# A change to a kernel

A Trainium2 kernel in raw Bass. Each change is traced through the code before it is run; then its result is given, and at the end why.

## The inputs

From the reference program:

~~~python
D_MODEL = 1024
BATCH = 1
SEQ = 256
DEPTH = 1
D_MIX = D_MODEL
HG_WIDTH = D_MIX // 2
HG_DK = 128
HG_DV = 128
HG_HEADS = HG_WIDTH // HG_DV
HG_CHUNK = 64
NSA_WIDTH = D_MIX - HG_WIDTH
NSA_DH = 64
NSA_HEADS = NSA_WIDTH // NSA_DH
NSA_KV_HEADS = 2
NSA_GROUP = NSA_HEADS // NSA_KV_HEADS
CMP_LEN = 32
CMP_STRIDE = 16
SLC_LEN = 64
SLC_TOPK = 16
WIN = 512
Q_BLOCK = 128
PLE_DIM = 256
PEER_HEADS = 8
PEER_NKEYS = 128
PEER_N = PEER_NKEYS * PEER_NKEYS
PEER_DKEY = 256
PEER_TOPK = 16
PEER_TOKEN_BLOCK = 128
EPS = 1e-6
KV_WIDTH = NSA_KV_HEADS * NSA_DH
SPLIT_SIZES = (HG_WIDTH, HG_WIDTH, HG_WIDTH, HG_WIDTH, NSA_WIDTH,
               KV_WIDTH, KV_WIDTH, KV_WIDTH, KV_WIDTH, KV_WIDTH, KV_WIDTH, 3 * NSA_HEADS)
SPLIT_POINTS = tuple(int(v) for v in np.cumsum(SPLIT_SIZES)[:-1])
D_IN = int(sum(SPLIT_SIZES))
DEPTH_2 = 2
GRID_W = 64
CTX_LEN = 256
N_MIXERS = 4
HEAD_DIM = 64
ROPE_THETA = 10000.0
NA_HEADS = 16
NA_WIN_H = 8
NA_WIN_W = 16
GQA_HEADS = 16
SWA_HEADS = 16
def setup_inputs(seed=0):
    out = dict(first_inputs(seed))
    for name, value in second_inputs(seed + 1).items():
        if name != "x":
            out[name + "_2"] = value
    return out
def setup_inputs(seed=0):
    import zlib
    import numpy as np
    out = dict(_drawn_inputs(seed))
    spreads = {}
    factors = {'hg_lb_logits': 5.987,
     'hg_out_norm': 4.235,
     'nsa_q_norm': 3.884,
     'nsa_k_norm': 4.191,
     'cmp_pe': 2.918,
     'nsa_out_norm': 3.095,
     'ffn_norm': 2.823,
     'ple_gate_norm': 8.0,
     'ada_b_2': 3.045,
     'norm_mix_2': 8.0,
     'norm_ffn_2': 8.0,
     'norm_final_2': 2.718,
     'na_rpb_2': 8.0,
     'gqa_q_gain_2': 8.0,
     'gqa_k_gain_2': 8.0}
    for name, (base, spread) in spreads.items():
        noise = np.random.default_rng([zlib.crc32(name.encode()), seed]).standard_normal(out[name].shape)
        drawn = base * np.exp(spread * noise) if base else spread * noise
        out[name] = __import__('jax').numpy.asarray(drawn.astype(out[name].dtype))
    for name, factor in factors.items():
        out[name] = (out[name] * factor).astype(out[name].dtype)
    return out
~~~

## The kernel

This version passes the check below. Parts that the changes do not touch are left out, as marked.

~~~python
from contextlib import ExitStack
import numpy as np
import concourse.bass as bass
from concourse import mybir
F32 = mybir.dt.float32
F32R = mybir.dt.float32r
I32 = mybir.dt.int32
BF16 = mybir.dt.bfloat16
U32 = mybir.dt.uint32
ACT = mybir.ActivationFunctionType
ALU = mybir.AluOpType
AX = mybir.AxisListType
P = 128
D = 1024
C = D // P
# ... lines 16 to 40 left out
TT = T + TC
# ... lines 42 to 115 left out
    def at(self, n):
        return self.base + n
    def advance(self, n):
        self.base += n
def build(nc, dr):
    ctx = ExitStack()
    with ctx:
        def sem(name):
            return ctx.enter_context(nc.semaphore(name))
# ... lines 125 to 139 left out
        eps = ctx.enter_context(nc.sbuf_tensor("eps", [P, 1], F32))
        idle = ctx.enter_context(nc.sbuf_tensor("idle", [P, 1], F32))
        mod = ctx.enter_context(nc.sbuf_tensor("mod", [P, LAYERS, N_MOD * C, 2], F32))
# ... lines 143 to 154 left out
        piece_used, raw_used = sem("piece_used"), sem("raw_used")
        x_loaded = [sem(f"x_loaded{i}") for i in range(C // 2)]
        vec_loaded, kon_loaded, mix_loaded, start_set = sem("vec_loaded"), sem("kon_loaded"), sem("mix_loaded"), sem("start_set")
        act_evacuated = signal("act_evacuated")
# ... lines 159 to 227 left out
        def loads(sp, upto):
            for g in range(next_load[0], min(upto, n_pieces)):
# ... lines 230 to 235 left out
                src, w, _, _ = pieces[g]
                sp.dma_start(raw[:, g % RAW, 0:w], src).then_inc(raw_loaded[g % RAW], 16)
# ... lines 238 to 246 left out
        def split_lo(dve, g):
            _, w, _, n = pieces[g]
            dve.wait_ge(hi_done, n + 1)
            dve.tensor_tensor(wlo[:, n % SPLIT, 0:w], raw[:, g % RAW, 0:w], whi[:, n % SPLIT, 0:w].bitcast(F32),
                              ALU.subtract).then_inc(lo_done, 1)
# ... lines 252 to 257 left out
        class Parted:
            def __init__(self, src, parts, chunks, after=0, loaded=None):
                self.src, self.parts, self.chunks, self.after, self.loaded = src, parts, chunks, after, loaded
                self.parted, self.lead = plain_parted, None
            def buffers(self, own):
                pass
            def act(self, act, before):
                if self.loaded:
                    act.wait_ge(self.loaded, 16)
                for c in range(self.chunks):
                    before(c)
                    act.activation(self.parts[0][:, c, :], self.src[:, c, :], ACT.Copy).then_inc(plain_rounded.h, 1)
            def pe(self, pe):
                pass
            def dve(self, dve, before):
                for c in range(self.chunks):
                    before(c)
                    dve.wait_ge(plain_rounded.h, plain_rounded.at(self.after + c + 1))
                    dve.tensor_tensor(self.parts[1][:, c, :], self.src[:, c, :], self.parts[0][:, c, :].bitcast(F32),
                                      ALU.subtract).then_inc(plain_parted.h, 1)
# ... lines 278 to 280 left out
        class Norm:
            def __init__(self, src, n, gain, shift=None, segs=1, parts=None, dst=None, logs=False, early=False, side=0, lead=None, space=None,
                         passes=None):
                self.src, self.n, self.gain, self.shift, self.segs = src, n, gain, shift, segs
                self.parts, self.x, self.logs, self.early = parts, dst, logs, early
                self.root_done, self.rstd_done, self.scaled, self.rounded, self.parted = norm_signals[side]
                self.lead, self.space = lead, space
                self.passes = passes or [tuple(range(segs))]
                self.bank = 4 if lead else 0
            def buffers(self, own):
                def ob(name, shape):
                    return own.enter_context(nc.sbuf_tensor(numbered(name), shape, F32))
                if self.space is not None:
                    self.root, self.rstd = self.space
                else:
                    self.rstd = ob("rstd", [P, self.n])
                    self.root = self.rstd if self.logs else ob("root", [P, self.n])
                if self.x is None:
# ... lines 299 to 301 left out
            def segment(self, s):
                w = self.n // self.segs
                return slice(s * w, s * w + w)
            def load_table(self, act):
                act.activation(idle[:, :], eps[:, :], ACT.Ln if self.logs else ACT.Sqrt)
            def squares(self, act, a, b, by=dve_evacuated, wide=1):
                for c in range(a, b, wide):
                    act.wait_ge(by.h, by.at(c + wide))
                    act.activation(self.x[:, c:c + wide, :], self.src[:, c:c + wide, :], ACT.Square).then_inc(early_squares.h, wide)
            def pool(self, pool, upto, wide=1):
                x = self.x if wide == 1 else self.x.rearrange("p (c w) t -> p c (w t)", w=wide)
                for c in range(1, upto + 1):
# ... lines 314 to 316 left out
                    pool.tensor_tensor(x[:, 0, :], x[:, 0, :], x[:, c, :], ALU.add).then_inc(folded.h, 1)
# ... lines 318 to 330 left out
            def inverse(self, act):
                act.activation(self.root[:, :], ps[:, self.bank, 0:self.n], ACT.Ln if self.logs else ACT.Sqrt,
                               bias=eps[:, :], scale=1.0 / D).then_inc(self.root_done.h, 1)
                if self.logs:
                    act.wait_ge(self.root_done.h, self.root_done.at(1))
                    act.activation(self.rstd[:, :], self.root[:, :], ACT.Exp, scale=-0.5).then_inc(self.rstd_done.h, 1)
            def round(self, act, a, b, before=None, turn=0):
                for c in range(a, b):
                    if before:
                        before(c)
                    act.wait_ge(self.scaled.h, self.scaled.at(turn * C + c + 1))
                    for s in self.passes[turn]:
                        t = self.segment(s)
                        kind, add = (ACT.Copy, {}) if self.shift is None else (ACT.Identity, {"bias": self.shift(c, s)})
                        ins = act.activation(self.parts[0][:, c, t], self.x[:, c, t], kind, **add)
                    ins.then_inc(self.rounded.h, 1)
            def invert(self, dve):
                if not self.logs:
                    dve.wait_ge(self.root_done.h, self.root_done.at(1))
                    dve.reciprocal(self.rstd[:, :], self.root[:, :]).then_inc(self.rstd_done.h, 1)
                dve.wait_ge(self.rstd_done.h, self.rstd_done.at(1))
# ... lines 352 to 375 stand in the diff
                if not self.early:
                    for i in range(C // 2):
                        act.wait_ge(x_loaded[i], 16)
                        act.activation(self.x[:, 2 * i, :], self.src[:, 2 * i, :], ACT.Square).then_inc(squares_done.h, 1)
                    act.wait_ge(start_set, 2)
                    self.load_table(act)
                    act.wait_ge(sums_done.h, sums_done.at(1))
                self.inverse(act)
                if self.parts:
                    self.round(act, 0, C, before)
            def pe(self, pe):
                if self.early:
# ... lines 388 to 393 left out
            def dve(self, dve, before):
# ... lines 395 to 397 left out
                if not self.early:
                    dve.memset(self.ones[:, :], 1.0).then_inc(start_set, 1)
                    dve.memset(eps[:, :], EPS).then_inc(start_set, 1)
                    for i in range(C // 2):
                        one, two = 2 * i, 2 * i + 1
                        dve.wait_ge(x_loaded[i], 16)
                        dve.tensor_tensor(x[:, two, :], self.src[:, two, :], self.src[:, two, :], ALU.mult).then_inc(dve_squares.h, 1)
                        dve.wait_ge(squares_done.h, squares_done.at(i + 1))
                        dve.wait_ge(dve_squares.h, dve_squares.at(i + 1))
                        dve.tensor_tensor(x[:, two, :], x[:, two, :], x[:, one, :], ALU.add).then_inc(pairs_done.h, 1)
                    dve.wait_ge(vec_loaded, 16)
                self.invert(dve)
                self.scale(dve, 0, C, before)
            def end(self):
                turns = len(self.passes)
                for s, n in ((self.root_done, 1), (self.rstd_done, 1), (self.scaled, turns * C)):
                    s.advance(n)
                if self.lead and self.lead.shifts is not None:
# ... lines 416 to 419 left out
                if self.parts:
                    self.rounded.advance(turns * C)
                    self.parted.advance(turns * C)
        class Lead:
            def __init__(self, first, parts, second, shifts=None, sums_at=3, made=None):
                self.first, self.parts, self.shifts, self.sums_at, self.made = first, parts, shifts, sums_at, made
# ... lines 426 to 429 left out
            def act_shift(self, act):
                if self.shifts is not None:
                    if self.made:
                        act.wait_ge(*self.made)
                    for s in range(self.shifts.shape[2]):
                        ins = act.activation(self.parts[0][:, :, s, T:T + 2], self.shifts[:, :, s:s + 1].broadcast_to([P, C, 2]), ACT.Copy)
                    ins.then_inc(lead_rounded.h, 1)
            def dve_shift(self, dve):
                if self.shifts is not None:
# ... lines 439 to 441 left out
                    for s in range(self.shifts.shape[2]):
                        ins = dve.tensor_tensor(self.parts[1][:, :, s, T:T + 2], self.shifts[:, :, s:s + 1].broadcast_to([P, C, 2]),
                                                self.parts[0][:, :, s, T:T + 2].bitcast(F32), ALU.subtract)
                    ins.then_inc(lead_parted.h, 1)
            def upto(self, c):
                return c + 1 + (self.shifts is not None)
            def act(self, act, norm, a, b, by):
                for c in range(a, b):
                    act.wait_ge(by.h, by.at(c + 1))
                    for s in range(norm.segs):
                        ins = act.activation(self.parts[0][:, c, s, 0:T], norm.src[:, c, norm.segment(s)], ACT.Copy, scale=norm.gain(c, s))
                    ins.then_inc(lead_rounded.h, 1)
            def dve(self, dve, norm, a, b):
                for c in range(a, b):
                    dve.wait_ge(lead_rounded.h, lead_rounded.at(self.upto(c)))
                    for s in range(norm.segs):
                        ins = dve.scalar_tensor_tensor(out=self.parts[1][:, c, s, 0:T], in0=norm.src[:, c, norm.segment(s)], scalar=norm.gain(c, s),
                                                       in1=self.parts[0][:, c, s, 0:T].bitcast(F32), op0=ALU.mult, op1=ALU.subtract)
                    ins.then_inc(lead_parted.h, 1)
            def pe(self, pe, norm, folds):
                n = T if self.shifts is None else T + 2
                for c in range(C):
# ... lines 464 to 469 left out
                    for j in range(2):
                        w = c % 4 * 2 * P + j * P
                        for s in range(norm.segs):
                            mm = products(pe, ps[:, norm.segs * j + s, 0:n], [y[:, at % SPLIT, w:w + P] for y in (whi, wlo)],
                                          [y[:, c, s, 0:n] for y in self.parts], c == 0, c == C - 1)
                    if c % 4 == 3:
                        mm.then_inc(piece_used, 1)
                for c in range(C):
# ... lines 478 to 480 left out
                    pe.wait_ge(norm.parted.h, norm.parted.at(c + 1))
                    for j in range(2):
                        w = c % 4 * 2 * P + j * P
                        place, columns, share = self.second(j)
                        mm = products(pe, place, [y[:, at % SPLIT, w:w + P] for y in (whi, wlo)], [y[:, c, columns] for y in norm.parts],
# ... lines 486 to 498 left out
            def dve_end(self, dve, norm):
# ... lines 500 to 505 left out
                norm.scale(dve, 0, C, lambda c: split_lo(dve, at[c]) if c in at else None)
            def finish(self, dve, norm, j):
                if self.shifts is not None:
# ... lines 509 to 511 left out
                    dve.tensor_tensor(place, place, norm.rstd[:, :].rearrange("p (s t) -> p s t", t=T), ALU.mult).then_inc(lead_scaled.h, 1)
            def out(self, act, norm, j, dst, kind):
                act.wait_ge(lead_scaled.h, lead_scaled.at(2 * j + 2))
                for s, place in enumerate(self.places(norm, j)):
                    ins = act.activation(dst[:, s * T:s * T + T], place, kind, bias=lead_bias[:, j, s:s + 1])
                return ins
            def out_low(self, dve, norm, j, low, high):
                for s, place in enumerate(self.places(norm, j)):
                    t = slice(s * T, s * T + T)
                    ins = dve.scalar_tensor_tensor(out=low[:, t], in0=place, scalar=lead_bias[:, j, s:s + 1], in1=high[:, t].bitcast(F32),
                                                   op0=ALU.add, op1=ALU.subtract)
                return ins
            def end(self):
                n = C + (self.shifts is not None)
# ... lines 526 to 532 left out
        def product_stage(first, x, tiles, before=None, sync=None, then=None, last=None, packed=False, woven=None, banks=None, free=None,
# ... lines 534 to 536 left out
            for n_pc, per, width, jobs in tiles:
                outs = []
                for j in jobs:
                    a_n += j[3] is not None
# ... lines 541 to 565 left out
            with ExitStack() as own, nc.Block() as block:
# ... lines 567 to 576 left out
                def _(pe):
# ... lines 578 to 593 left out
                    for t, (n_pc, per, width, jobs) in enumerate(tiles):
# ... lines 595 to 597 left out
                        if freed(t) >= 0:
                            a_out, d_out = spans[freed(t)][1][-1]
                            if a_out:
                                pe.wait_ge(act_evacuated.h, act_evacuated.at(a_out))
                            if d_out:
                                pe.wait_ge(dve_evacuated.h, dve_evacuated.at(d_out))
                        for w in range(g0, g0 + n_pc - (END if t == LAST else 0)):
                            n, wp = parts_of(w, per, width)
                            pe.wait_ge(lo_done, n + 1)
                            for i in range(per):
                                c = (w - g0) * per + i
                                if before and not lead and t == 0:
                                    pe.wait_ge(before.parted.h, before.parted.at(c + 1))
                                if lead and len(before.passes) > 1 and t == LAST:
                                    pe.wait_ge(before.parted.h, before.parted.at(C + c + 1))
# ... lines 613 to 619 left out
                    if then:
# ... lines 621 to 623 left out
                        if a_out:
                            pe.wait_ge(act_evacuated.h, act_evacuated.at(a_out))
# ... lines 626 to 643 left out
                def _(act):
                    def take_out(t):
# ... lines 646 to 649 left out
                        if lead and t == 0:
                            for j, job in enumerate(tiles[t][3]):
                                if job[3] is not None:
                                    job[3](act, j).then_inc(act_evacuated.h, 1)
                            return
                        act.wait_ge(piece_used, pieces[ids[g0 + tiles[t][0] - 1]][3] + 1)
                        for j, job in enumerate(tiles[t][3]):
                            if job[3] is not None:
                                job[3](act, filled(t, j)).then_inc(act_evacuated.h, 1)
# ... lines 659 to 777 left out
        def parted(high, low, scale=1.0):
            return (lambda act, place: act.activation(high, place, ACT.Copy, scale=scale),
                    lambda dve, place: dve.scalar_tensor_tensor(out=low, in0=place, scalar=scale, in1=high.bitcast(F32), op0=ALU.mult, op1=ALU.subtract))
        def copied(n, dst, scale=None):
# ... lines 782 to 787 left out
        class AdaLot:
# ... lines 789 to 813 left out
            def out_act(self, act):
                a, b = self.a, self.b
                act.wait_ge(ada_turned, b)
                for t in range(a, b):
                    to = mod[:, :, :, :].rearrange("p l j s -> p (l j s)")[:, 32 * t:32 * t + 32].rearrange("p (q j s) -> p q j s", q=4, j=4)
                    got = ps[:, self.banks[2], 32 * (t - a):32 * (t - a) + 32].rearrange("p (j q s) -> p q j s", j=4, q=4)
                    ins = act.activation(to, got, ACT.Copy)
                ins.then_inc(ada_out.h, 1)
        mixer = ctx.enter_context(ExitStack())
        def mb(name, shape):
            return mixer.enter_context(nc.sbuf_tensor(name, shape, F32))
# ... lines 825 to 868 left out
        class Woven:
# ... lines 870 to 955 left out
            def dve(self, dve, w):
# ... lines 957 to 992 left out
                if w == 19:
                    dve.wait_ge(act_evacuated.h, act_evacuated.at(4))
                    dve.wait_ge(oml_done, 1)
                    for h in range(HG_HEADS):
                        ins = dve.tensor_scalar(sig[:, h, :], sig[:, h, :], oml[:, h:h + 1], lb[:, h:h + 1], ALU.mult, ALU.add)
# ... lines 998 to 1051 left out
        with ExitStack() as own, nc.Block() as block:
            def ob(name, shape):
                return own.enter_context(nc.sbuf_tensor(name, shape, F32))
# ... lines 1055 to 1066 left out
            S = ob("S", [P, 3, 512])
# ... lines 1068 to 1212 left out
            def _(dve):
                def hg(i):
# ... lines 1215 to 1223 left out
                    if i in (4, 5):
# ... lines 1225 to 1227 left out
                        for h in range(HG_HEADS):
                            end = n * HG_CHUNK + HG_CHUNK - 1
                            o = slice(h * P, h * P + P)
                            ins = dve.scalar_tensor_tensor(out=S[:, n, o], in0=S[:, n - 1, o], scalar=G[:, h, end:end + 1], in1=ps[:, 6 + n % 2, o],
# ... lines 1232 to 1284 left out
                for i in range(NS + 4):
                    if i < NS:
# ... lines 1287 to 1290 left out
                        for half in range(2):
                            slope = float(2.0 ** (-8.0 * (c + NSA_G * half + 1) / NSA_HEADS))
                            ins = dve.scalar_tensor_tensor(out=sc[:, i % 2, half, :].rearrange("p (a t) -> p a t", a=2),
# ... lines 1294 to 1301 left out
                    if 0 <= i - 1 < NS:
# ... lines 1303 to 1311 left out
                        for half in range(2):
                            ins = dve.tensor_scalar(pr[:, u % 3, half, 0:T], pr[:, u % 3, half, 0:T], coef[:, u % 3, 2 * half:2 * half + 1], None, ALU.mult)
# ... lines 1314 to 1323 left out
            def _(act):
# ... lines 1325 to 1332 left out
                for i in range(NS + 3):
# ... lines 1334 to 1351 left out
                    if 0 <= i - 1 < NS:
                        u = i - 1
                        act.wait_ge(nsa_link, 3 * u + 3)
                        for half in range(2):
                            ins = act.activation(pr[:, u % 3, half, T:2 * T], pr[:, u % 3, half, T:2 * T], ACT.Copy, scale=coef[:, u % 3, 2 * half + 1:2 * half + 2])
# ... lines 1357 to 1379 left out
        keys_right.enter_context(nc.sbuf_tensor("right_spacer", [P, 16], F32, side="right"))
        xH = [keys_right.enter_context(nc.sbuf_tensor(n, [P, C, T], F32R, side="right")) for n in ("xT_hi", "xT_lo")]
        def xs(name, shape):
            return x_space.enter_context(nc.sbuf_tensor(name, shape, F32, side="right"))
# ... lines 1384 to 1389 left out
        product_stage(at_wout, aH, wide_tiles(C, T, add_to_tokens), before=Parted(mixT, aH, C), then=ffn_norm)
        mixer.close()
        peer = ctx.enter_context(ExitStack())
        gbuf = peer.enter_context(nc.sbuf_tensor("gated", [P, PK_KEYS, T], F32))
        keys_space = peer.enter_context(ExitStack())
        def pb(name, shape, dt=F32):
            return keys_space.enter_context(nc.sbuf_tensor(name, shape, dt))
# ... lines 1397 to 1445 left out
        with nc.Block() as block:
# ... lines 1447 to 1503 left out
            def _(act):
# ... lines 1505 to 1509 left out
                def weigh(r):
                    act.wait_ge(hot, r + 1)
                    for q in range(BATCH):
                        t = BATCH * r + q
                        ins = act.activation(ohs[:, r % 2, 1, q, :], ohs[:, r % 2, 1, q, :], ACT.Copy, scale=wT[:, t:t + 1])
                    ins.then_inc(hot_weighted, 1)
                for i in range(GROUPS):
# ... lines 1517 to 1523 left out
                    if e:
                        ins = act.activation(place[:, 0:e], place[:, 0:e], ACT.Gelu_apprx_tanh)
                    if e < T:
                        ins = act.activation(gbuf[:, i, e:T], place[:, e:T], ACT.Gelu_apprx_tanh)
# ... lines 1528 to 1670 left out
        def right(name, shape, dt=F32):
            return tokens.enter_context(nc.sbuf_tensor(name, shape, dt, side="right"))
# ... lines 1673 to 1780 left out
        lead_bias = ctx.enter_context(nc.sbuf_tensor("lead_bias", [P, 2, 2], F32))
        ctx.enter_context(nc.sbuf_tensor("wide_spacer", [P, 112], F32))
# ... lines 1783 to 1789 left out
        def mix_norm(i, parts, made=None):
# ... lines 1791 to 1800 left out
        def lead_space(own, name, segs, spacer=True):
            if spacer:
                own.enter_context(nc.sbuf_tensor(name + "_spacer", [P, 8], F32))
            return [own.enter_context(nc.sbuf_tensor(f"{name}_{n}", [P, C, segs, LEAD_ROW], F32R)) for n in ("hi", "lo")]
        def finish_modulations(dve):
# ... lines 1806 to 1808 left out
            for i in range(LAYERS):
                for g, name, at in ((gs1, "mix2", C), (gs2, "ffn2", 4 * C)):
                    ins = dve.scalar_tensor_tensor(out=g[:, i, :, :], in0=mod[:, i, at:at + C, :], scalar=1.0,
                                                   in1=v(name, i * C, C).unsqueeze(2).broadcast_to([P, C, 2]), op0=ALU.add, op1=ALU.mult)
            ins.then_inc(mod_step, 1)
        with ExitStack() as own:
            def ob(name, shape, dt=F32):
                return own.enter_context(nc.sbuf_tensor(name, shape, dt))
# ... lines 1817 to 1836 left out
            def gated(n):
                def add(dve, place):
# ... lines 1839 to 1856 left out
        def attention(steps, name, on_dve, bias_loaded=None, load_bias=None, scale_of=None):
            N, PER = len(steps), 4
            BLOCKS = N // PER
            with ExitStack() as own, nc.Block() as block:
# ... lines 1861 to 1892 left out
                def _(pe):
# ... lines 1894 to 1906 left out
                    for i in range(N + 3):
                        if i < N:
# ... lines 1909 to 1911 left out
                            passes = ((0, 0), (0, 1), (1, 0))[:2 * len(q[0]) - 1]
# ... lines 1913 to 1967 left out
                                    dve.tensor_copy(pT[:, u % 2, 512 * t:512 * t + 512], ps[:, turn_bank(("turn", u, t)), :]).then_inc(dve_turned_out.h, 1)
# ... lines 1969 to 1999 left out
                def _(act):
                    for i in range(N + 5):
# ... lines 2002 to 2013 left out
                        if i < N:
# ... lines 2015 to 2020 left out
                            for half in range(2):
                                act.activation(pr[:, i % 3, half * 512:half * 512 + nk(i)], scores(i)[:, half, :], ACT.Exp, bias=nm[:, i % 3, half:half + 1],
                                               scale=scale_of(i)[:, half:half + 1] if scale_of else 1.0,
# ... lines 2024 to 2030 left out
        def add_gated(i, n, at, w):
            def go(dve, place):
                for s in range(w // T):
                    o = h2[:, n, s * T:s * T + T]
                    ins = dve.scalar_tensor_tensor(out=o, in0=place[:, s * T:s * T + T], scalar=mod[:, i, at + n, s:s + 1], in1=o, op0=ALU.mult, op1=ALU.add)
                return ins
            return None, go
        class Final(Norm):
# ... lines 2039 to 2047 left out
            def tail_act(self, act):
                self.load_table(act)
                for c in range(C):
                    self.squares(act, c, c + 1, added)
                    if c % 2 == 0:
                        act.activation(self.weighted_of(c), self.src[:, c, :], ACT.Copy, scale=self.gain(c, 0)).then_inc(self.weighted_act.h, 1)
                act.wait_ge(early_sums.h, early_sums.at(1))
                act.activation(self.small[:, 0, :], ps[:, 4:4 + TB, 0], ACT.Sqrt,
                               bias=eps[:, :], scale=1.0 / D).then_inc(self.root_done.h, 1)
                act.wait_ge(self.turned.h, self.turned.at(2))
                act.wait_ge(self.rstd_done.h, self.rstd_done.at(1))
                for half in range(2):
                    o = slice(half * 512, half * 512 + 512)
                    act.activation(self.out[:, o], ps[:, half, :], ACT.Copy, scale=self.small[:, 1, 0:1]).then_inc(self.rows_act.h, 1)
            def tail_dve(self, dve, c):
                if c % 2:
                    dve.wait_ge(added.h, added.at(c + 1))
                    dve.tensor_scalar(self.weighted_of(c), self.src[:, c, :], self.gain(c, 0), None, ALU.mult).then_inc(self.weighted_dve.h, 1)
# ... lines 2066 to 2073 left out
            def turn(self, pe, c):
                done = self.weighted_dve if c % 2 else self.weighted_act
                pe.wait_ge(done.h, done.at(c // 2 + 1))
                for b in range(TB):
                    at = c * T + b * P
                    mm = pe.transpose(ps[:, 2 * b + c // 4, c % 4 * P:c % 4 * P + P], self.weighted[:, at:at + P], k("ident"))
                return mm
            def tail_pe(self, pe, folds):
# ... lines 2082 to 2094 left out
                self.turn(pe, C - 1).then_inc(self.turned.h, 1)
# ... lines 2096 to 2102 left out
        def feed_forward(i, w, norm, then):
            parts = norm.parts
# ... lines 2105 to 2107 left out
            with ExitStack() as own, nc.Block() as block:
                if w == T:
                    own.enter_context(nc.sbuf_tensor("hid_spacer", [P, 8], F32))
# ... lines 2111 to 2124 left out
                def _(pe):
# ... lines 2126 to 2129 left out
                    for half in range(2):
                        if half == 1:
                            pe.wait_ge(act_evacuated.h, act_evacuated.at(2))
# ... lines 2133 to 2140 left out
                    for t in range(2, TILES):
                        pe.wait_ge(act_evacuated.h, act_evacuated.at(4 * (t - 2) + 4))
                        pe.wait_ge(dve_evacuated.h, dve_evacuated.at(4 * (t - 2) + 4))
                        for g in range(g1 + 4 * t, g1 + 4 * t + 4):
                            wp = weights(g)
                            for c in (2 * (g - g1 - 4 * t), 2 * (g - g1 - 4 * t) + 1):
                                for j in range(4):
                                    at = c % 2 * 512 + j * P
                                    mm = products(pe, bank(t, j), [y[:, at:at + P] for y in wp], [y[:, c, :] for y in parts], c == 0, c == C - 1)
                            mm.then_inc(piece_used, 1)
                    order = [*ODD, *EVEN] if TILES % 2 else [*EVEN, *ODD]
                    for f in range(FC - 2):
                        wp = weights(g2 + f)
                        for n in order:
                            if f == 0 and n in (order[0], order[4]):
                                t = TILES - 2 if n == order[0] else TILES - 1
                                pe.wait_ge(act_evacuated.h, act_evacuated.at(4 * t + 2))
# ... lines 2158 to 2178 left out
                def _(act):
                    def take_out(t):
                        act.wait_ge(piece_used, pieces[g1 + 4 * t + 3][3] + 1)
                        for j in range(2):
                            if t == 0:
                                lead.out(act, norm, j, tmp[:, j, :], ACT.Silu).then_inc(act_evacuated.h, 1)
                            else:
                                act.activation(tmp[:, (2 * t + j) % 4, :], bank(t, j), ACT.Silu).then_inc(act_evacuated.h, 1)
                        for j in range(2):
                            act.wait_ge(dve_evacuated.h, dve_evacuated.at(4 * t + j + 1))
                            act.activation(hid[0][:, 2 * t + j, :], tmp[:, (2 * t + j) % 4, :], ACT.Copy).then_inc(act_evacuated.h, 1)
# ... lines 2190 to 2208 left out
                def _(dve):
                    def take_out(t):
                        dve.wait_ge(piece_used, pieces[g1 + 4 * t + 3][3] + 1)
                        for j in range(2):
                            x = tmp[:, (2 * t + j) % 4, :]
                            dve.wait_ge(act_evacuated.h, act_evacuated.at(4 * t + j + 1))
                            dve.tensor_tensor(x, bank(t, 2 + j), x, ALU.mult).then_inc(dve_evacuated.h, 1)
                        for j in range(2):
                            f = 2 * t + j
                            dve.wait_ge(act_evacuated.h, act_evacuated.at(4 * t + j + 3))
                            dve.tensor_tensor(hid[1][:, f, :], tmp[:, f % 4, :], hid[0][:, f, :].bitcast(F32), ALU.subtract).then_inc(dve_evacuated.h, 1)
# ... lines 2220 to 2248 left out
            for sig, n in ((act_evacuated, 4 * TILES), (dve_evacuated, 4 * TILES), (added, C), (column_done, C - 1)):
# ... lines 2250 to 2253 left out
        with ExitStack() as own:
            def ob(name, shape):
                return own.enter_context(nc.sbuf_tensor(name, shape, F32))
# ... lines 2257 to 2267 left out
            product_stage(at_qkv[0], x2H,
                          split_tiles(C, TT, lead_key, lambda n: parted(*(x[:, n, :] for x in kH)))
                          + wide_tiles(C, TT, lambda n: parted(*(x[:, n, :] for x in qH), DH ** -0.5))
# ... lines 2271 to 2288 left out
        mix1_norm = feed_forward(0, TT, ffn0_norm, in_hid)
        with ExitStack() as own:
            def ob(name, shape):
                return own.enter_context(nc.sbuf_tensor(name, shape, F32))
# ... lines 2293 to 2295 left out
            rope_loaded = sem("rope_loaded")
            gq_squared, gq_sum, gq_log, gq_rstd, gq_normed = (sem(n) for n in ("gq_squared", "gq_sum", "gq_log", "gq_rstd", "gq_normed"))
            swap_done, cos_done, rope_step = (sem(n) for n in ("swap_done", "cos_done", "rope_step"))
            groups = [(kT[:, c, :], kT[:, c:c + 1, 0:T], "gqa_k") for c in range(2)]
            groups += [(qT[:, c:c + 2, :].rearrange("p c t -> p (c t)"), qT[:, c:c + 2, :], "gqa_q") for c in range(0, C, 2)]
            sq, rstd, rot, cosine = (ob(n, [P, w, 512]) for n, w in (("gqa_squares", 6), ("gqa_rstd", 2), ("rot", 2), ("cosine", 2)))
            swap_q, row_log, row_rstd = ob("swap_q", [P, P]), ob("row_log", [P, TB * HEADS]), ob("row_rstd", [P, TB * HEADS])
            ORDER = (2, 3, 0, 1, 4, 5)
            rows_summed, rows_logged, gained = again(hg_scored, TB), again(hg_turned, TB), again(hg_copied, TB)
            def load_rope(sp):
                sp.dma_start(rope[:, :, :].rearrange("p a t -> p (a t)"), dr["rope_consts"][:, 0:2 * T]).then_inc(rope_loaded, 16)
                sp.dma_start(swap[:, :], dr["rope_consts"][:, 2 * T:]).then_inc(rope_loaded, 16)
            def columns(x, n):
# ... lines 2309 to 2315 stand in the diff
                        pe.wait_ge(act_evacuated.h, act_evacuated.at(2))
# ... lines 2317 to 2323 stand in the diff
                        for b in range(TB):
                            for c in range(C):
                                at = 2 * (C * b + c)
# ... lines 2327 to 2332 stand in the diff
                    pe.wait_ge(gained.h, gained.at(1))
                    if n < 2:
                        pe.wait_ge(gq_normed, n + 1)
                    else:
                        pe.wait_ge(act_evacuated.h, act_evacuated.at(n + 1))
                    if m >= 2:
                        pe.wait_ge(rope_step, 2 * m - 3)
                    pe.matmul(columns(ps[:, 2:4, :], n), (swap if n < 2 else swap_q)[:, :], groups[n][1], start=True, stop=True).then_inc(swap_done, 1)
# ... lines 2341 to 2350 stand in the diff
                    if w == 11:
                        act.wait_ge(rows_summed.h, rows_summed.at(1))
                        act.activation(row_log[:, :], ps[:, 0, 0:TB * HEADS], ACT.Ln, bias=eps[:, :], scale=1.0 / DH).then_inc(rows_logged.h, 1)
                        act.wait_ge(rows_logged.h, rows_logged.at(1))
                        act.activation(row_rstd[:, :], row_log[:, :], ACT.Exp, scale=-0.5)
                def dve(self, dve, w):
# ... lines 2357 to 2375 stand in the diff
                        dve.wait_ge(rope_step, 2 * m - 2)
                        dve.wait_ge(gq_normed, n + 1)
                        dve.tensor_tensor(columns(cosine, n), groups[n][1], table(0, n), ALU.mult).then_inc(cos_done, 1)
                    else:
                        dve.wait_ge(act_evacuated.h, act_evacuated.at(n + 1))
                        if m >= 2:
                            dve.wait_ge(rope_step, 2 * m - 2)
                        dve.scalar_tensor_tensor(out=columns(cosine, n), in0=groups[n][1], scalar=v("gqa_q"), in1=table(0, n), op0=ALU.mult,
                                                 op1=ALU.mult).then_inc(cos_done, 1)
                def turn(self, dve, n):
                    m = ORDER.index(n)
                    dve.wait_ge(swap_done, m + 1)
                    dve.tensor_tensor(columns(rot, n), columns(ps[:, 2:4, :], n), table(1, n), ALU.mult).then_inc(rope_step, 1)
                    dve.wait_ge(rope_step, 2 * m + 1)
                    dve.wait_ge(cos_done, m + 1)
                    dve.tensor_tensor(groups[n][1], columns(rot, n), columns(cosine, n), ALU.add).then_inc(rope_step, 1)
# ... lines 2392 to 2398 left out
            def lead_keys(n):
                def go(act, j):
                    mix1_norm.lead.out(act, mix1_norm, j, sq[:, n, :], ACT.Square).then_inc(gq_squared, 1)
                    return mix1_norm.lead.out(act, mix1_norm, j, groups[n][0], ACT.Identity)
# ... lines 2403 to 2405 left out
            product_stage(at_qkv[1], x2H, [
# ... lines 2407 to 2410 left out
                (2, 4, 256, [first("tall", slice(0, 256), 0), ("tall", slice(0, 256), P, lambda act, place: act.activation(two_blocks(0), place, ACT.Copy), None),
                             first("tall", slice(0, 256), 2 * P), ("tall", slice(0, 256), 3 * P, None, lambda dve, place: dve.tensor_copy(two_blocks(2), place))])],
                          before=mix1_norm, sync=load_rope, packed=True, woven=Rope(), banks=[0, 4, 5, 6, 4], free={2: -1, 3: -1, 4: 2})
# ... lines 2414 to 2510 left out
~~~

## The check

Each version is built for the chip and then run in the instruction-level simulator with its race detector on. The run must end, and the outputs must be finite and agree with the reference within bounds. A version can fail by a data race, a semaphore race, a deadlock, NaN or inf, wrong values, a read of memory that it has not written, or a refusal by the build. The simulator fills memory that was never written with NaN and refuses most reads of bytes that still belong to an earlier tile.

## Change 1, to the kernel above

~~~diff
--- before.py
+++ after.py
@@ -352,24 +352,28 @@
             def scale(self, dve, a, b, before=None, turn=0):
                 for c in range(a, b + 1):
                     if c < b:
-                        for s in self.passes[turn]:
-                            t = self.segment(s)
-                            ins = dve.scalar_tensor_tensor(out=self.x[:, c, t], in0=self.src[:, c, t], scalar=self.gain(c, s), in1=self.rstd[:, t],
-                                                           op0=ALU.mult, op1=ALU.mult)
-                        ins.then_inc(self.scaled.h, 1)
+                        self.scale_chunk(dve, c, turn)
                     if self.parts and c > a:
                         if before:
                             before(c - 1)
-                        dve.wait_ge(self.rounded.h, self.rounded.at(turn * C + c))
-                        for s in self.passes[turn]:
-                            t = self.segment(s)
-                            low, high = self.parts[1][:, c - 1, t], self.parts[0][:, c - 1, t].bitcast(F32)
-                            if self.shift is None:
-                                ins = dve.tensor_tensor(low, self.x[:, c - 1, t], high, ALU.subtract)
-                            else:
-                                ins = dve.scalar_tensor_tensor(out=low, in0=self.x[:, c - 1, t], scalar=self.shift(c - 1, s), in1=high,
-                                                               op0=ALU.add, op1=ALU.subtract)
-                        ins.then_inc(self.parted.h, 1)
+                        self.low_chunk(dve, c - 1, turn)
+            def scale_chunk(self, dve, c, turn):
+                for s in self.passes[turn]:
+                    t = self.segment(s)
+                    ins = dve.scalar_tensor_tensor(out=self.x[:, c, t], in0=self.src[:, c, t], scalar=self.gain(c, s), in1=self.rstd[:, t],
+                                                   op0=ALU.mult, op1=ALU.mult)
+                ins.then_inc(self.scaled.h, 1)
+            def low_chunk(self, dve, c, turn):
+                dve.wait_ge(self.rounded.h, self.rounded.at(turn * C + c + 1))
+                for s in self.passes[turn]:
+                    t = self.segment(s)
+                    low, high = self.parts[1][:, c, t], self.parts[0][:, c, t].bitcast(F32)
+                    if self.shift is None:
+                        ins = dve.tensor_tensor(low, self.x[:, c, t], high, ALU.subtract)
+                    else:
+                        ins = dve.scalar_tensor_tensor(out=low, in0=self.x[:, c, t], scalar=self.shift(c, s), in1=high,
+                                                       op0=ALU.add, op1=ALU.subtract)
+                ins.then_inc(self.parted.h, 1)
             def act(self, act, before):
                 if self.lead:
                     return
@@ -2309,7 +2313,7 @@
                 return x[:, ORDER.index(n) % 2, 0:groups[n][1].shape[1] * T].rearrange("p (c t) -> p c t", t=T)
             def table(j, n):
                 return rope[:, j:j + 1, :].broadcast_to([P, groups[n][1].shape[1], T])
-            CONTEXT_AT = {5: (0,), 6: (1, 2), 7: (3, 4), 8: (5, 6), 9: (7,)}
+            CONTEXT_AT = {5: (0, 1), 6: (2, 3), 7: (4, 5), 8: (6, 7)}
             class Rope:
                 def pe(self, pe, w):
                     if w == 5:
@@ -2317,7 +2321,7 @@
                         for n in range(2):
                             pe.wait_ge(gq_squared, n + 1)
                             pe.matmul(ps[:, n, :], k("ones64"), sq[:, n, :], start=True, stop=True).then_inc(gq_sum, 1)
-                    for n in {6: (2,), 8: (3,), 9: (0, 1), 10: (4, 5)}.get(w, ()):
+                    for n in {8: (2,), 9: (3,), 10: (0, 1)}.get(w, ()):
                         self.swapped(pe, n)
                     if w == 10:
                         pe.wait_ge(gq_log, 1)
@@ -2327,6 +2331,8 @@
                                 mm = pe.matmul(ps[:, 0, at:at + 2], sq[:, 2 + c // 2, c % 2 * T + b * P:c % 2 * T + b * P + P],
                                                k("ones64", 0, P).rearrange("p (h n) -> p h n", h=2)[:, :, 0], start=True, stop=True)
                         mm.then_inc(rows_summed.h, 1)
+                        self.swapped(pe, 4)
+                        self.swapped(pe, 5)
                 def swapped(self, pe, n):
                     m = ORDER.index(n)
                     pe.wait_ge(rope_loaded, 32)
@@ -2341,10 +2347,13 @@
                 def act(self, act, w):
                     if w in CONTEXT_AT:
                         mix1_norm.round(act, CONTEXT_AT[w][0], CONTEXT_AT[w][-1] + 1, turn=1)
-                    if w == 7:
+                    if w == 5:
+                        act.activation(idle[:, :], eps[:, :], ACT.Ln)
+                    if w == 9:
                         for n in range(2):
                             act.wait_ge(gq_sum, n + 1)
                             act.activation(rstd[:, n, :], ps[:, n, :], ACT.Ln, bias=eps[:, :], scale=1.0 / DH).then_inc(gq_log, 1)
+                    if w == 10:
                         for n in range(2):
                             act.wait_ge(gq_log, n + 1)
                             act.activation(rstd[:, n, :], rstd[:, n, :], ACT.Exp, scale=-0.5).then_inc(gq_rstd, 1)
@@ -2357,19 +2366,29 @@
                     if w == 5:
                         dve.wait_ge(rope_loaded, 32)
                         dve.tensor_scalar(swap_q[:, :], swap[:, :], v("gqa_q"), None, ALU.mult).then_inc(gained.h, 1)
-                    if w in CONTEXT_AT:
-                        mix1_norm.scale(dve, CONTEXT_AT[w][0], CONTEXT_AT[w][-1] + 1, turn=1)
-                    if w == 8:
+                    for c in CONTEXT_AT.get(w, ()):
+                        mix1_norm.low_chunk(dve, c, 1)
+                    for c in CONTEXT_AT.get(w + 1, ()):
+                        mix1_norm.scale_chunk(dve, c, 1)
+                    if w == 9:
+                        self.kept(dve, 2)
+                        self.turn(dve, 2)
+                        self.kept(dve, 3)
+                    if w == 10:
+                        self.turn(dve, 3)
                         for n in range(2):
                             dve.wait_ge(gq_rstd, n + 1)
                             dve.scalar_tensor_tensor(out=groups[n][0], in0=groups[n][0], scalar=v("gqa_k"), in1=rstd[:, n, :], op0=ALU.mult, op1=ALU.mult).then_inc(gq_normed, 1)
-                    for n in {7: (2,), 9: (3,), 10: (0, 1)}.get(w, ()):
-                        self.turn(dve, n)
-                    for n in {6: (2,), 8: (3,), 9: (0, 1), 11: (4, 5)}.get(w, ()):
-                        self.kept(dve, n)
+                    if w == 10:
+                        self.kept(dve, 0)
+                        self.kept(dve, 1)
                     if w == 11:
-                        self.turn(dve, 4)
-                        self.turn(dve, 5)
+                        for n in (0, 1):
+                            self.turn(dve, n)
+                        for n in (4, 5):
+                            self.kept(dve, n)
+                        for n in (4, 5):
+                            self.turn(dve, n)
                 def kept(self, dve, n):
                     m = ORDER.index(n)
                     if n < 2:
~~~

### Trace

1. Hunks in order.
- `scale` is split into `scale_chunk` and `low_chunk`. Signals: `scaled`, `rounded`, `parted`. Buffers: `x`, `parts`.
- `CONTEXT_AT` becomes {5:(0,1), 6:(2,3), 7:(4,5), 8:(6,7)}.
- PE swaps move: n=2 to w=8, n=3 to w=9, n=0,1 to w=10. Swaps 4 and 5 go after `rows_summed` at w=10. PSUM banks 0, 2, 3.
- ACT gets a dummy Ln into `idle` at w=5. The `gq_log` pair moves to w=9 and the Exp pair to w=10.
- DVE does the low parts at w and scales the next pair at w (for w+1). The `kept` and `turn` calls are redistributed over w=9, 10, 11.

2. Is `scale` itself unchanged? For chunk c<b it scales; for c>a it handles c-1. The old wait was `rounded.at(turn * C + c)` for chunk c-1. `low_chunk(c-1)` waits `turn*C + (c-1) + 1`, the same value. Operands match, and `before(c - 1)` still precedes the wait. Equivalent for turn 0.

3. Context pass by hand, with C=8.
- DVE w=4: `scale_chunk` 0, 1, so `scaled` reaches base+10.
- ACT w=5: `round(0, 2, turn=1)` waits at(9) and at(10), then `rounded` reaches 10.
- DVE w=5: `low_chunk` 0, 1 waits at(9) and at(10), then scales 2, 3.
- Middle, w=6: ACT rounds 2, 3 (waits 11, 12), which DVE supplied at w=5.
- Last, w=8: low 6, 7 waits at(15) and at(16); `get(9)` is empty.

All 8 chunks get scaled, rounded and parted once, so `end` advancing `turns * C` agrees. ACT at w waits only on DVE at w-1, and DVE at w on ACT at w, so no cycle arises. Last-tile PE waits `parted.at(C + c + 1)` are served by w=8, earlier than the old w=9.

4. Does DVE call the hook at w=4? The old dictionaries all start at 5, so nothing printed proves that hook 4 runs on DVE after the lead's `dve_end`. If it were skipped, chunks 0 and 1 would never be scaled and ACT w=5 would hang. The calling line is left out. The method form `dve(self, dve, w)` with tests on w suggests a call for every w; this stays a residual risk.

5. Can the w=4 writes into `x` hit a reader? The turn-1 segments are those of `self.passes[1]`. Turn-0 low parts read `x` on DVE itself. The ACT round of turn 0 is ahead of those low parts through `rounded`. With turn 1 in a segment of `x` of its own, no turn-0 reader is hit. Closed, subject to step 4.

6. PE swaps. ORDER=(2,3,0,1,4,5), so m is 0, 1, 2, 3, 4, 5 in issue order. The new PE order is 2 (w=8), 3 (w=9), 0, 1, 4, 5 (w=10), still ORDER, so `swap_done` counts hold.
- Swap 2 and swap 3 wait `act_evacuated` 3 and 4, at the same w as before or later.
- Swap 0 (m=2) waits `gq_normed` 1 and `rope_step` 1.
- Swap 1 waits `gq_normed` 2 and `rope_step` 3.
- Swap 4 waits `rope_step` 5, swap 5 waits 7.

7. DVE order.
- w=9: kept 2 (`cos_done` 1), turn 2 (`swap_done` 1, `rope_step` 1, 2), kept 3 (`cos_done` 2).
- w=10: turn 3 (`swap_done` 2 from PE w=9; steps 3, 4), then the two `gq_normed` operations, then kept 0 (`rope_step` 2) and kept 1 (`rope_step` 4), giving `cos_done` 4.
- w=11: turn 0 (`swap_done` 3, steps 5, 6), turn 1 (`swap_done` 4, steps 7, 8), kept 4 (`rope_step` 6), kept 5 (`rope_step` 8), turn 4, turn 5.

Every own-engine wait is met by an earlier DVE instruction. `cos_done` order equals ORDER.

8. Slot reuse. `rot` and `cosine` have 2 slots by m%2. Kept 0 overwrites cosine slot 0, read by turn 2's add, which is step 2; it waits 2. Turn 0 overwrites rot slot 0 after the same wait. Turn 1 uses rot slot 1 after kept 1's wait for 4. Kept 4 waits 6 and kept 5 waits 8. These are ordered by real completions, as VectorE needs.

PSUM: swap 0 writes bank 2 after step 1, turn 2's only PSUM read. Swap 1 writes bank 3 after step 3. Swap 4 after 5, swap 5 after 7. Each meets the Trainium skill's PSUM page, which asks for semaphores by bank.

9. Deadlock around w=10. PE hook 10 needs `gq_normed`, which DVE makes at w=10 after `gq_rstd` from ACT w=10. That needs `gq_log` (ACT w=9), which needs `gq_sum` (PE w=5). No loop. DVE w=10's turn 3 needs swap 3, from PE w=9. Fine.

Swaps 4 and 5 now need turns 0 and 1, which sit in DVE w=11, where before they sat in w=10. DVE w=11 first needs its weight splits, hence `hi_done` for about piece 11, hence a freed slot of piece 11-SPLIT. PE before hook 10 has issued piece 10. With a two-slot split and no look-ahead that suffices; with look-ahead of one it depends on SPLIT. Those lines are left out, so a hang is conceivable but not shown.

ACT w=11 waits `rows_summed`, which now precedes swaps 4 and 5 on PE, so ACT does not wait on the later swaps.

10. Bank 0. `gq_sum` writes banks 0 and 1 at w=5; ACT reads at w=9, later than before. Swaps use only 2 and 3, and the stage's banks are [0,4,5,6,4], with tile 0 alone on 0. The rows matmuls into bank 0 follow `pe.wait_ge(gq_log, 1)`, the completed read of bank 0. ACT's read of bank 1 is another bank. Closed.

11. ACT tables and `idle`. The dummy Ln reads `eps`, set at the kernel's start, and writes `idle`, as `load_table` does on the same engine. The later Copy and Identity rounds are filler in every set, as the Trainium skill's ScalarE page says. Exp at w=10 waits `gq_log` n+1 before the in-place `rstd` update. Sound.

12. Data order on groups. `gq_normed` rewrites `groups[n][0]` before kept 0/1 (which wait `gq_normed`) and before PE's swap. Turns overwrite groups only after `swap_done` and `cos_done`. Moving swaps 4 and 5 after the rows matmuls touches only `sq` and bank 0. No value changes.

13. Weighing: counts, slots and banks close. The riskiest new access is swap 4's write of bank 2, closed by its wait for `rope_step` 5, made by turn 0 at DVE w=11. The remaining doubt is a hang from unseen lines: hook 4 on DVE, or split look-ahead at w=11. The forecast is a pass, with a deadlock as the first alternative.

Verdict before the run: it passes the check (chance of passing: 73 in 100).

### Result

The version failed with a data race.

~~~text
RaceCondition: Single-core race (core 0)
READ(gqa_squares) without proper synchronization with prior op WRITE(gqa_squares) which is Activation instruction #1599, but this READ is only synchronized with Activation instructions through #1597.
Prior Instruction I-21362 : ACT Activation wait:S[piece_used]>=426 out=[dt.float32@gqa_squares_set+2048:[[3072, 128], [1, 512]]] in=[dt.float32@ps_set+3072:[[4096, 128], [1, 512]], 0, 1, 0] func=ActivationFunctionType.Square  update:S[gq_squared]++1
Current Instruction I-21220 :  PE Matmult out=[dt.float32@ps_set+8:[[4096, 128], [1, 2]]] in=[dt.float32@kon_set+256:[[556, 128], [64, 2]], dt.float32@gqa_squares_set+2048:[[3072, 128], [1, 128]]] start_tensor_calc=True stop_tensor_calc=True tile_size=(128, 128) tile_position=(0, 0) 
~~~

## Trying a fix

The current instruction is a PE row-sum matmul. Its PSUM offset 8 equals `2 * (C * b + c)` at b=0, c=4, so it reads `sq[:, 4, :]`, offset 4*512=2048. The prior write is ACT Square #1599, which raises `gq_squared`; PE is ordered only through ACT #1597. Before the change, `swapped(pe, 4)` and `swapped(pe, 5)` preceded these matmuls, and their waits for `act_evacuated` 5 and 6 also covered the squares. Moving both swaps behind the row sums removed that cover; swaps 0 and 1 wait only for `gq_normed`. The repair must order all squares of groups 2 to 5 before the row sums. One wait for `act_evacuated.at(6)` beside the `gq_log` wait does so and keeps the new swap order. No other printed reader has lost this wait.

~~~diff
--- before.py
+++ after.py
@@ -2326,4 +2326,5 @@
                     if w == 10:
                         pe.wait_ge(gq_log, 1)
+                        pe.wait_ge(act_evacuated.h, act_evacuated.at(6))
                         for b in range(TB):
                             for c in range(C):
~~~

The added wait is the last count that the old order required in PE hook 10 before the same reads, so it covers every group's square and changes no total. ACT needed no row sum to reach that count before, so a new cycle there is unlikely. The first fault may hide another: swaps 4 and 5 wait for turns 0 and 1 in DVE hook 11, behind left-out piece splits, and could still deadlock. A pass is likelier. Chance of passing: 84 in 100.

The patched version passed the check.

The run confirms the cure in the simulator and shows no deadlock from swaps 4 and 5; the patched version was not run on a chip. The try says that swaps 0 and 1 "wait only for `gq_normed`"; `swapped` also waits for `rope_loaded`, `gained` and `rope_step` 1 and 3. That six evacuations cover the squares rests partly on the left-out `first`. Early row sums cannot overlap later squares, as before the change.

## Why change 1 failed

The deciding rule is the one in the Trainium skill's architecture overview: engines run independently, and only a semaphore orders one engine's read after another's write.

Before the change, the loop ending `10: (4, 5)}.get(w, ())` put `pe.wait_ge(act_evacuated.h, act_evacuated.at(n + 1))` for n=4 and n=5 ahead of the row sums. The waits for 3 and 4 that remain ahead, from swaps 2 and 3, are too low.

On a chip. The failing version could sum stale or half-written squares (not run).

The trace in hindsight. Step 12 held the fault and closed it on an assertion: "Moving swaps 4 and 5 after the rows matmuls touches only `sq` and bank 0. No value changes." It never asked who writes `sq[:, 2 + c // 2, ...]` or which wait orders that write before the read.

Step 6 gave the `act_evacuated` waits of swaps 2 and 3 but, for swaps 4 and 5, listed only `rope_step` 5 and 7, dropping `at(5)` and `at(6)`. Step 10 looked at the rows block for bank 0 alone. Step 4's "The old dictionaries all start at 5" is also false: `CONTEXT_AT` does, and the others start at 6 or 7. Its point, that none of them has an entry for 4, holds.

The printed code was enough to raise the question, although the query squares are issued in left-out lines. The rows block's own wait is `pe.wait_ge(gq_log, 1)`, which concerns ACT's read of the first key sum in PSUM bank 0 and not the query squares in `sq`. The `else` branch of `swapped` shows the waits that the two moved calls carried, and the diff shows them crossing the block.

Step 13 therefore ranked the wrong risks: the suspected hangs at hook 4 and at w=11 did not occur, and the patched version keeps both arrangements.

To carry over. When a call that contains semaphore waits moves later on an engine's queue, list its waits and check, for each instruction it now follows, whether that instruction's reads or writes were ordered only by them.
